# A change to a kernel

A Trainium2 kernel in raw Bass for eight cores. Each change is traced through the code before it is run; then its result is given, and at the end why.

## The inputs

From the reference program:

~~~python
D_MODEL = 1024
BATCH = 16
SEQ = 2048
DEPTH = 2
EPS = 1e-6
POOL_WINDOWS = (2, 4, 8, 16)
POOL_GROUPS = 4
POOL_DH = D_MODEL // 8
POOL_WIDTH = POOL_GROUPS * POOL_DH
CONV_WIDTH = D_MODEL // 2
CONV_K = 3
AB_IN = POOL_WIDTH + 3 * CONV_WIDTH
AB_OUT = POOL_WIDTH + CONV_WIDTH
SGU_CHUNK = 128
SGU_GROUPS = 4
SGU_DH = D_MODEL // 8
SGU_WIDTH = SGU_GROUPS * SGU_DH
SB_HEADS = 8
SB_DH = 64
SB_WIDTH = SB_HEADS * SB_DH
SB_BLOCK = 128
CD_IN = 2 * SGU_WIDTH + 3 * SB_WIDTH
CD_OUT = SGU_WIDTH + SB_WIDTH
D_FF = 4 * D_MODEL
N_AB = (DEPTH + 1) // 2
N_CD = DEPTH // 2
kernel_name = 'hybrid_pool_conv_sgu_stickbreak_trunk'
def setup_inputs(seed: int = 0) -> dict:
    key = jax.random.key(seed)
    ks = jax.random.split(key, 20)
    nrm = jax.random.normal
    f32 = jnp.float32
    res_scale = 1.0 / math.sqrt(2 * DEPTH)
    return {
        'x': nrm(ks[0], (BATCH, SEQ, D_MODEL), f32),
        'mix_norm_g': 1.0 + 0.01 * nrm(ks[1], (DEPTH, D_MODEL), f32),
        'mlp_norm_g': 1.0 + 0.01 * nrm(ks[2], (DEPTH, D_MODEL), f32),
        'ab_w_in': nrm(ks[3], (N_AB, D_MODEL, AB_IN), f32) * D_MODEL ** -0.5,
        'pool_w': nrm(ks[4], (N_AB, POOL_GROUPS, POOL_DH, POOL_DH), f32) * POOL_DH ** -0.5,
        'pool_scale': 1.0 + 0.02 * nrm(ks[5], (N_AB, POOL_GROUPS, POOL_DH), f32),
        'conv_w': nrm(ks[6], (N_AB, CONV_K, CONV_WIDTH), f32) * CONV_K ** -0.5,
        'conv_b': 0.01 * nrm(ks[7], (N_AB, CONV_WIDTH), f32),
        'ab_w_out': nrm(ks[8], (N_AB, AB_OUT, D_MODEL), f32) * AB_OUT ** -0.5 * res_scale,
        'cd_w_in': nrm(ks[9], (N_CD, D_MODEL, CD_IN), f32) * D_MODEL ** -0.5,
        'sgu_norm_g': 1.0 + 0.01 * nrm(ks[10], (N_CD, SGU_WIDTH), f32),
        'sgu_norm_b': 0.01 * nrm(ks[11], (N_CD, SGU_WIDTH), f32),
        'sgu_w': nrm(ks[12], (N_CD, SGU_GROUPS, SGU_CHUNK, SGU_CHUNK), f32) * SGU_CHUNK ** -0.5,
        'sgu_b': 1.0 + 0.01 * nrm(ks[13], (N_CD, SGU_GROUPS, SGU_CHUNK), f32),
        'cd_w_out': nrm(ks[14], (N_CD, CD_OUT, D_MODEL), f32) * CD_OUT ** -0.5 * res_scale,
        'mlp_w1': nrm(ks[15], (DEPTH, D_MODEL, D_FF), f32) * D_MODEL ** -0.5,
        'mlp_w2': nrm(ks[16], (DEPTH, D_FF, D_MODEL), f32) * D_FF ** -0.5 * res_scale,
        'final_norm_g': 1.0 + 0.01 * nrm(ks[17], (D_MODEL,), f32),
    }
~~~

## The kernel

This version passes the check below. Parts that the changes do not touch are left out, as marked.

~~~python
import contextlib
import numpy as np
import concourse.bass as bass
import concourse.mybir as mybir
from concourse.bass_utils import run_bass_kernel_spmd
F32 = mybir.dt.float32
BF16 = mybir.dt.bfloat16
AF = mybir.ActivationFunctionType
ALU = mybir.AluOpType
NCORES = 8
SEQ = 2048
D = 1024
NSEQ = 2
EPS = 1e-6
RING = 16
NEG = -30000.0
ENGS = ("pe", "act", "dve", "pool", "sp")
class LT:
    __slots__ = ("name", "w", "rs")
    def __init__(self, name):
        self.name = name
        self.w = None
        self.rs = []
class Op:
    __slots__ = ("eng", "fn", "waits", "dma", "chan", "val", "sig", "vc", "idx", "val2")
class Sched:
    def __init__(self, nc):
        self.nc = nc
        self.ops = {e: [] for e in ENGS}
        self.cur = {e: {} for e in ENGS}
        self.dma_gen = {}
    def alias(self, new_lts, old_lts):
        pend = []
        for t in old_lts:
            if t.w is not None:
                pend.append(t.w)
            pend.extend(t.rs)
        for t in new_lts:
            t.rs = list(t.rs) + pend
    def op(self, eng, fn, reads=(), writes=(), dma_key=None):
        o = Op()
        o.eng = eng
        o.fn = fn
        o.dma = dma_key is not None
        o.sig = o.dma
        o.idx = len(self.ops[eng])
        deps = []
        for t in reads:
            if t.w is not None:
                deps.append(t.w)
        for t in writes:
            if t.w is not None:
                deps.append(t.w)
            deps.extend(t.rs)
        cur = self.cur[eng]
        waits = []
        for d in deps:
            if (not d.dma) and (not o.dma) and d.eng == "pe" and eng == "pe":
                continue
            if cur.get(d.chan, -1) >= d.val:
                continue
            waits.append(d)
            d.sig = True
            for k, v in d.vc.items():
                if cur.get(k, -1) < v:
                    cur[k] = v
        best = {}
        for d in waits:
            if d.chan not in best or best[d.chan].val < d.val:
                best[d.chan] = d
        o.waits = list(best.values())
        if o.dma:
            g = self.dma_gen.get(dma_key, 0) + 1
            self.dma_gen[dma_key] = g
            o.chan = ("dma", dma_key)
            o.val = g
        else:
            o.chan = eng
            o.val = o.idx
        vc = dict(cur)
        vc[o.chan] = o.val
        o.vc = vc
        for t in reads:
            t.rs.append(o)
        for t in writes:
            t.w = o
            t.rs = []
        self.ops[eng].append(o)
        return o
    def emit(self, final_waits=()):
# ... lines 91 to 100 left out
        with contextlib.ExitStack() as st:
            esem = {e: st.enter_context(nc.semaphore("s_" + e)) for e in ENGS}
            dsem = {k: st.enter_context(nc.semaphore("d_%d" % i)) for i, k in enumerate(dma_keys)}
            block = st.enter_context(nc.Block())
            def semval(d):
                if d.dma:
                    return dsem[d.chan[1]], 16 * d.val
                return esem[d.eng], d.val2
# ... lines 109 to 125 left out
            block.tensor(run("pe"))
            block.scalar(run("act"))
            block.vector(run("dve"))
            block.gpsimd(run("pool"))
            block.sync(run("sp"))
HT = 1024
NT = 2
NS = 11
def _blk(W, col0):
    return np.ascontiguousarray(
        W[:, col0:col0 + 128].reshape(8, 128, 128).transpose(1, 0, 2)).reshape(128, 1024)
def _mov(W, col0):
    m = np.ascontiguousarray(
        W[:, col0:col0 + 512].reshape(8, 128, 512).transpose(1, 0, 2)).reshape(128, 4, 1024)
    return [np.ascontiguousarray(m[:, i]) for i in range(4)]
def _mlp_blocks(inp, l):
    w1 = inp["mlp_w1"][l]
    w2 = inp["mlp_w2"][l]
    out = []
    for q in range(4):
        for j in range(8):
            out.append(_blk(w1, (q * 8 + j) * 128))
        for c in range(8):
            out.append(_blk(w2[q * 1024:(q + 1) * 1024], c * 128))
    return out
def _prep_weights(inp):
# ... lines 152 to 168 left out
    blocks += _mov(w, 2048)
    assert len(blocks) == NB1
    w = inp["cd_w_out"][0]
    for c in range(8):
        blocks.append(_blk(w, c * 128))
    blocks += _mlp_blocks(inp, 1)
    wblk = np.ascontiguousarray(np.stack(blocks, 0)).astype(np.float32, copy=False)
    def col8(v):
        return v.reshape(8, 128).T
# ... lines 178 to 191 left out
    cf = np.concatenate([
        gv, rc.reshape(128, 64),
        np.tile(inp["sgu_norm_g"][0].reshape(1, 512), (128, 1)),
        np.tile(inp["sgu_norm_b"][0].reshape(1, 512), (128, 1)),
        np.tile(inp["sgu_b"][0].reshape(1, 512), (128, 1)),
# ... lines 197 to 204 left out
    tril = np.tile((j <= k).astype(np.float32), (1, 4))
    sg = np.concatenate([wT, tril], axis=1).astype(np.float32)
    return dict(wblk=wblk, cf=cf, cb=cb, sg=sg)
NB1 = 108
NB2 = 72
NBLK = NB1 + NB2
NCF = 1664
ZB = (0, 1, 2)
AVB = 3
NRMB = 4
NA = 4
WM = 0.4
WB = 0.6
WD2 = 112 + 32 * WB
WD1 = 32 * WM + WD2
LAG = 6
DB = (5, 6, 7)
class Builder:
    def __init__(self):
        nc = self.nc = bass.Bass("TRN2", target_bir_lowering=False)
        self.S = Sched(nc)
        self.xT = nc.dram_tensor("xT", [NSEQ, D, SEQ], F32, kind="ExternalInput").ap()
        self.wblk = nc.dram_tensor("wblk", [NBLK, 128, 1024], F32, kind="ExternalInput").ap()
        self.cf_d = nc.dram_tensor("cf", [128, NCF], F32, kind="ExternalInput").ap()
        self.cb_d = nc.dram_tensor("cb", [128, 768], F32, kind="ExternalInput").ap()
        self.sg_d = nc.dram_tensor("sg", [128, 1024], F32, kind="ExternalInput").ap()
        self.oT = nc.dram_tensor("oT", [NSEQ, D, SEQ], F32, kind="ExternalOutput").ap()
        self.hsp = nc.dram_tensor("hsp", [NSEQ, 2, 128, 8, HT], F32, kind="Internal").ap()
        self.wbf = nc.dram_tensor("wbf", [NBLK, 128, 1024], BF16, kind="Internal").ap()
        self.L_wbf = [None] * NBLK
        self.mixd = nc.dram_tensor("mixd", [NSEQ, 2, 128, 8, HT], BF16, kind="Internal").ap()
        self.off = 16512
        self.lim = 229344
        self.tick = 0
        self.seq = 0
        self.pend = []
        self.out_ops = []
        self.blk_next = 0
        self.blk_use = 0
        self.blk_done = 0
        self.copies = []
        self.bank_rr = 0
        self.ns = 0
        self.nsq = 0
        self.nms = 0
        self.nvb = 0
        self.nab = 0
        self.nacc = {}
        self.reserved = set()
        self.flip = 0
        self.seen = set()
        self._alloc()
    def sb(self, name, shape, dt, off=None):
        n = 1
        for s in shape[1:]:
            n *= s
        nbytes = n * (4 if dt == F32 else 2)
        nbytes = (nbytes + 31) // 32 * 32
        if off is None:
            off = self.off
            self.off += nbytes
            assert self.off <= self.lim, (name, self.off)
        return self.nc.alloc_sbuf_tensor_at(name, list(shape), dt, offset=off)
    def _alloc(self):
        nc = self.nc
        sb = self.sb
        self.hT = sb("hT", [128, 8, HT], F32)
        self.xn = sb("xn", [128, 8, HT], BF16)
        self.mix = sb("mix", [128, 8, HT], BF16)
        self.xnf = sb("xnf", [128, 8, HT // 2], F32, off=self.off - 32 * HT)
        self.mixf = sb("mixf", [128, 8, HT // 2], F32, off=self.off - 16 * HT)
        self.wring = sb("wring", [128, RING, 1024], BF16)
        self.kT_off = self.off
        self.kT = sb("kT", [128, 4, SEQ], BF16)
        self.V = sb("V", [128, 16, 512], BF16)
        self.qT = sb("qT", [128, 4, HT], BF16)
        self.cf = sb("cfs", [128, NCF], F32)
        self.cb = sb("cbs", [128, 768], BF16)
        self.wmt = sb("wmt", [128, 512], BF16)
        self.sq = [sb("sq%d" % i, [128, 512], F32) for i in range(2)]
        self.acc = [sb("acc%d" % i, [128, 512], F32) for i in range(2)]
        self.accb = [sb("accb%d" % i, [128, 512], BF16) for i in range(2)]
        self.st = [sb("st%d" % i, [128, 528], F32) for i in range(NS)]
        self.vb = [sb("vb%d" % i, [128, 512], BF16) for i in range(4)]
        self.st6 = sb("st6", [128, 4, 8], F32)
        self.hc = sb("hc", [128, 4, 2], F32)
        self.hp = sb("hp", [128, 4, 16], F32)
        self.R = [sb("R%d" % i, [128, 520], F32) for i in range(2)]
        self.A = [sb("A%d" % i, [128, 512], BF16) for i in range(NA)]
        self.AT = [sb("AT%d" % i, [128, 4, 512], BF16) for i in range(3)]
        self.cc = sb("cc", [128, 16], F32)
        self.one = sb("one", [128, 512], BF16)
        self.ones = self.one[:, 0:128]
        self.qp = [sb("qp%d" % i, [128, 512], BF16) for i in range(4)]
        self.sgst = sb("sgst", [128, 1024], F32, off=self.kT_off)
        self.ps = [nc.alloc_psum_tensor("ps%d" % i, [128, 1024], F32) for i in range(4)]
        self.L_bank = [LT("bank%d" % i) for i in range(8)]
        self.L_h = [[LT("h%d_%d" % (c, t)) for t in range(NT)] for c in range(8)]
        self.L_xn = [[LT("xn%d_%d" % (c, t)) for t in range(NT)] for c in range(8)]
        self.L_mix = [[LT("mix%d_%d" % (c, t)) for t in range(NT)] for c in range(8)]
        self.L_ring = [LT("ring%d" % i) for i in range(RING)]
        self.L_k = [[LT("k%d_%d" % (a, t)) for t in range(4)] for a in range(4)]
        self.L_V = [LT("V%d" % n) for n in range(16)]
        self.L_q = [[[LT("q%d%d%d" % (a, t, h)) for h in range(2)] for t in range(NT)] for a in range(4)]
        self.L_cf, self.L_cg, self.L_cb, self.L_wmt, self.L_ones = (LT(x) for x in ("cf", "cg", "cb", "wmt", "ones"))
        self.L_sq = [LT("sq%d" % i) for i in range(2)]
        self.L_acc = [LT("acc%d" % i) for i in range(2)]
        self.L_accb = [LT("accb%d" % i) for i in range(4)]
        self.L_st = [LT("st%d" % i) for i in range(NS)]
        self.L_vb = [LT("vb%d" % i) for i in range(4)]
        self.L_st6 = [LT("st6%d" % i) for i in range(4)]
        self.L_hc = [LT("hc%d" % i) for i in range(4)]
        self.L_hp = [LT("hp%d" % i) for i in range(4)]
        self.L_R = [LT("R%d" % i) for i in range(2)]
        self.L_A = [LT("A%d" % i) for i in range(NA)]
        self.L_AT = [[LT("AT%d%d" % (i, r)) for r in range(4)] for i in range(3)]
        self.L_cc = [LT("cc%d" % i) for i in range(16)]
        self.L_Rw = [LT("Rw%d" % i) for i in range(2)]
        self.L_qp = [LT("qp%d" % i) for i in range(4)]
        self.L_sgst = LT("sgst")
        self.L_hsp = [[[[LT("hsp") for t in range(NT)] for c in range(8)] for f in range(2)] for s in range(NSEQ)]
        self.L_md = [[[[LT("md") for t in range(NT)] for c in range(8)] for f in range(2)] for s in range(NSEQ)]
    def bank_ap(self, i):
        return self.ps[i // 2][:, (i % 2) * 512:(i % 2) * 512 + 512]
    def dbank(self):
        i = DB[self.bank_rr]
        self.bank_rr = (self.bank_rr + 1) % len(DB)
        return i
    def stile(self):
        while self.ns in self.reserved:
            self.ns = (self.ns + 1) % NS
        i = self.ns
        self.ns = (self.ns + 1) % NS
        return self.st[i], self.L_st[i]
    def nextab(self, more=False):
        i = self.nab
        if more and i >= 2:
            self.nab = (i + 1) % (2 + NA)
            return self.A[i - 2], self.L_A[i - 2]
        i %= 2
        self.nab = (i + 1) % (2 + NA if more else 2)
        return self.accb[i], self.L_accb[i]
    def later(self, d, fn, key=None):
        self.pend.append((self.tick + d, self.seq, key, fn))
        self.seq += 1
    def _run(self, item):
        self.pend.remove(item)
        item[3]()
    def step(self):
        self.tick += 1
        while True:
            due = [p for p in self.pend if p[0] <= self.tick]
            if not due:
                break
            self._run(min(due, key=lambda p: p[:2]))
    def need(self, key):
        while any(p[2] == key for p in self.pend):
            self._run(min(self.pend, key=lambda p: p[:2]))
    def copy_out(self, gb, b, slot):
        self.S.op("sp", lambda e: e.dma_start(out=self.wbf[b], in_=self.wring[:, slot, :]),
                  reads=[self.L_ring[slot]], writes=[self.L_wbf[b]], dma_key=("wb", slot))
    def prefetch(self, upto=None, after=()):
        while self.blk_next < min(self.blk_done + RING, len(self.blk_seq)) and (upto is None or self.blk_next < upto):
            gb = self.blk_next
            if gb == 2:
                self.S.op("pool", lambda e: e.dma_start(out=self.cb[:], in_=self.cb_d), reads=after,
                          writes=[self.L_cb], dma_key="cb")
            self.need(("cp", gb - RING))
            slot = gb % RING
            b = self.blk_seq[gb]
            L = self.L_ring[slot]
            if self.L_wbf[b] is None:
                self.S.op("pool", (lambda slot, b: (lambda e: e.dma_start(out=self.wring[:, slot, :], in_=self.wblk[b])))(slot, b),
                          reads=after, writes=[L], dma_key=("ring", slot))
                if gb >= RING and (b < NB1 or b % 2 or b in self.seen):
                    self.L_wbf[b] = LT("wbf")
                    self.copies.append((gb, b, slot))
                self.seen.add(b)
            else:
                self.S.op("sp", (lambda slot, b: (lambda e: e.dma_start(out=self.wring[:, slot, :], in_=self.wbf[b])))(slot, b),
                          reads=[self.L_wbf[b]], writes=[L], dma_key=("hring", slot))
            self.blk_next += 1
    def take(self, n):
        self.prefetch()
        gb = self.blk_use
        self.blk_use += n
        assert self.blk_use <= self.blk_next
        for i, x in enumerate([x for x in self.copies if x[0] < self.blk_use]):
            self.copies.remove(x)
            self.later(2 + i, (lambda x: (lambda: self.copy_out(*x)))(x), ("cp", x[0]))
        return [(gb + i) % RING for i in range(n)]
    def release(self, n=1):
        self.blk_done += n
        self.prefetch()
    def group(self, pairs, evac):
        bi = self.dbank()
        ap = self.bank_ap(bi)
        n = len(pairs)
        for i, (l, r, lts) in enumerate(pairs):
            self.S.op("pe", (lambda l, r, i: (lambda pe: pe.matmul(ap, lhsT=l, rhs=r, start=(i == 0), stop=(i == n - 1))))(l, r, i),
                      reads=lts, writes=[self.L_bank[bi]])
        evac(ap, self.L_bank[bi])
        self.step()
    def wgroup(self, slot, rhs, L_rhs, t, evac, order=range(8)):
        ts = slice(t * 512, (t + 1) * 512)
        self.group([(self.wring[:, slot, k * 128:(k + 1) * 128], rhs[:, k, ts], [self.L_ring[slot], L_rhs[k][t]])
                    for k in order], evac)
    def tgroup(self, slot0, n, evac):
        ns = slice(n * 128, (n + 1) * 128)
        self.group([(self.xn[:, k, ns], self.wring[:, slot0 + k // 2, (k % 2) * 512:(k % 2) * 512 + 512],
                     [self.L_ring[slot0 + k // 2], self.L_xn[k][n // 4]]) for k in range(8)], evac)
    def setup(self):
        S = self.S
        S.op("dve", lambda e: e.memset(self.one[:], 1.0), writes=[self.L_ones])
        for t in range(NT):
            for c in range(8):
                self.load_x(0, 0, c, t, t, ("sp", "act")[c % 2])
                if t == 0 and c == 1:
                    S.op("sp", lambda e: e.dma_start(out=self.cf[:, 0:128], in_=self.cf_d[:, 0:128]),
                         writes=[self.L_cf], dma_key="cf")
        for gb in range(RING):
            self.prefetch(gb + 1, [self.L_h[(1, 3, 5, 6, 7)[min(gb, 4)]][1]])
        S.op("sp", lambda e: e.dma_start(out=self.sgst[:], in_=self.sg_d), reads=[self.L_ring[5]],
             writes=[self.L_sgst], dma_key="sgst")
        S.op("sp", lambda e: e.dma_start(out=self.cf[:, 128:NCF], in_=self.cf_d[:, 128:NCF]),
             writes=[self.L_cg], dma_key="cg")
        S.alias([x for r in self.L_k for x in r], [self.L_sgst])
# ... lines 432 to 434 left out
    def setup_late(self):
        S = self.S
        S.op("pool", lambda e: e.tensor_tensor(out=self.wmt[:], in0=self.sgst[:, 0:512], in1=self.sgst[:, 512:1024],
                                               op=ALU.mult),
             reads=[self.L_sgst], writes=[self.L_wmt])
        S.alias([x for r in self.L_k for x in r], [self.L_sgst])
    def ph(self, t):
        return t ^ self.flip
    def load_x(self, s, f, c, t, p, eng="sp", after=()):
        tok = f * HT + t * 512
        self.S.op(eng, lambda e: e.dma_start(
            out=self.hT[:, c, p * 512:(p + 1) * 512], in_=self.xT[s, c * 128:(c + 1) * 128, tok:tok + 512]),
                  reads=after, writes=[self.L_h[c][p]], dma_key=("h", c, p))
    def load_h(self, s, f, c, t, p):
        ts = slice(t * 512, (t + 1) * 512)
        self.S.op("sp", lambda e: e.dma_start(out=self.hT[:, c, p * 512:(p + 1) * 512], in_=self.hsp[s, f, :, c, ts]),
                  reads=[self.L_hsp[s][f][c][t]], writes=[self.L_h[c][p]], dma_key=("h", c, p))
    def spill_h(self, s, f, c, t):
        p = self.ph(t)
        ts = slice(t * 512, (t + 1) * 512)
        self.S.op("sp", lambda e: e.dma_start(out=self.hsp[s, f, :, c, ts], in_=self.hT[:, c, p * 512:(p + 1) * 512]),
                  reads=[self.L_h[c][p]], writes=[self.L_hsp[s][f][c][t]], dma_key=("hs", c, t))
    def load_mix(self, s, f, t, dst=None, L_dst=None):
        ts = slice(t * 512, (t + 1) * 512)
        dst, L_dst = (self.mix, self.L_mix) if dst is None else (dst, L_dst)
        self.S.op("sp", lambda e: e.dma_start(out=dst[:, :, ts], in_=self.mixd[s, f, :, :, ts]),
                  reads=[self.L_md[s][f][c][t] for c in range(8)],
                  writes=[L_dst[c][t] for c in range(8)], dma_key=("mx", t))
    def load_next(self, nxt, c, t, p):
        if nxt is None:
            return
        kind, s, f = nxt
        if kind == 1:
            self.load_x(s, f, c, t, p)
        else:
            self.load_h(s, f, c, t, p)
    def norm_chunk(self, c, t, gcol, d=1, final=None, on_pe=False, src=None, lag=3, rate=2):
        S = self.S
# ... lines 473 to 476 left out
        def h_in(k):
            if src is not None:
                return src[k][0][:, 0:512], src[k][1]
            return self.hT[:, k, p * 512:(p + 1) * 512], self.L_h[k][p]
        def square():
# ... lines 482 to 492 left out
            hin, L_hin = h_in(c)
            S.op("act", lambda e: e.activation(out=out[:], in_=hin, func=AF.Square), reads=[L_hin], writes=[L_out])
            if on_pe:
                self.later(1, lambda: last(st, out, L_out, c == 0, c == 7), key)
            elif c > 0:
                a, L_a = self.acc[st], self.L_acc[st]
                res, L_res = (a, L_a) if c < 7 else self.nextab()
                S.op("pool", lambda e: e.tensor_tensor(out=res[:], in0=a[:], in1=out[:], op=ALU.add),
                     reads=[L_a, L_out], writes=[L_res])
                if c == 7:
                    self.later(lag, lambda: last(NRMB, res, L_res, True, True), key)
        def last(bi, ab, L_ab, start, stop):
            nb = self.bank_ap(bi)
# ... lines 506 to 510 left out
            L_nb = self.L_bank[bi]
            S.op("act", lambda e: e.activation(out=nb, in_=nb, func=AF.Ln, scale=1.0 / D, bias=self.cf[:, 60:61]),
                 reads=[L_nb, self.L_cf], writes=[L_nb])
            S.op("act", lambda e: e.activation(out=nb, in_=nb, func=AF.Exp, scale=-0.5), reads=[L_nb], writes=[L_nb])
            for k in range(8):
                self.later(1 + k // rate, (lambda k: (lambda: apply(k, nb, L_nb)))(k), key)
        def apply(k, ms, L_ms):
            g = self.cf[:, gcol + k:gcol + k + 1]
            hin, L_hin = h_in(k)
            rd = [L_hin, L_ms, self.L_cf]
            if final is None:
                S.op("dve", lambda e: e.scalar_tensor_tensor(
                    out=self.xn[:, k, ts], in0=hin, scalar=g, in1=ms, op0=ALU.mult, op1=ALU.mult),
                     reads=rd, writes=[self.L_xn[k][t]])
                if src is not None and k == 7:
                    self.reserved.clear()
                return
            s, f, nxt = final
            tok = f * HT + t * 512
            dst = self.oT[s, k * 128:(k + 1) * 128, tok:tok + 512]
            if t == 1 and nxt is not None and nxt[0] == 1:
                buf, L = (self.xnf, self.L_xn) if k < 4 else (self.mixf, self.L_mix)
                m = 2 * (k % 4)
# ... lines 534 to 547 left out
        else:
            self.later(d, square, key)
    def add_h(self, c, t):
        p = self.ph(t)
        h = self.hT[:, c, p * 512:(p + 1) * 512]
        def evac(ap, L):
            self.S.op("dve", lambda e: e.tensor_tensor(out=h, in0=ap, in1=h, op=ALU.add),
                      reads=[L, self.L_h[c][p]], writes=[self.L_h[c][p]])
        return evac
    def back(self, norm=None, before=None, order=range(8), src=None):
        slots = self.take(8)
        rhs, L_rhs = (self.mix, self.L_mix) if src is None else src
        for t in range(NT):
            if before is not None:
                before(t)
            for c in range(8):
                self.wgroup(slots[c], rhs, L_rhs, t, self.add_h(c, t), order)
                if norm is not None:
                    norm(c, t)
                if t == NT - 1:
                    self.release()
                yield 1 if norm is None else WB
    def mlp(self, gcol, norm, before_last=None, after_up=None):
        S = self.S
        for q in range(4):
            slots = self.take(8)
            if q == 3 and before_last is not None:
                before_last()
            for t in range(NT):
                self.need(("xn", t))
                ts = slice(t * 512, (t + 1) * 512)
                for j in range(8):
                    def evac(ap, L, j=j, t=t, ts=ts):
                        r, L_r = self.stile()
                        S.op("act", lambda e: e.activation(out=r[:, 0:512], in_=ap, func=AF.Relu),
                             reads=[L], writes=[L_r])
                        if j % 2:
                            S.op("dve", lambda e: e.tensor_tensor(out=self.mix[:, j, ts], in0=r[:, 0:512],
                                                                  in1=r[:, 0:512], op=ALU.mult),
                                 reads=[L_r], writes=[self.L_mix[j][t]])
                        else:
                            S.op("act", lambda e: e.activation(out=self.mix[:, j, ts], in_=r[:, 0:512], func=AF.Square),
                                 reads=[L_r], writes=[self.L_mix[j][t]])
                    self.wgroup(slots[j], self.xn, self.L_xn, t, evac)
                    if t == NT - 1:
                        self.release()
                    if q == 3 and j == 7 and after_up is not None:
                        after_up(t)
                    yield 1
            last = q == 3
            yield from self.back(norm if last else None)
    def mixer0(self, s, f, first):
        S = self.S
# ... lines 601 to 605 left out
        if True:
            if True:
                for t, i in order:
                    self.need(("xn", t))
                    ts = slice(t * 512, (t + 1) * 512)
                    head = f == 0 and t == 0
                    sl = slots[4 * i:4 * i + 4]
                    xb, L_xb = self.stile()
# ... lines 614 to 621 left out
                    if head:
                        S.op("pool", (lambda u: (lambda e: e.memset(u[:, 0:2], 0.0)))(u), writes=[L_u])
                        S.op("pool", (lambda a: (lambda e: e.memset(a[:, 0:16], 0.0)))(a), writes=[L_a])
                    else:
                        S.op("pool", (lambda u, i: (lambda e: e.tensor_copy(out=u[:, 0:2], in_=self.hc[:, i, :])))(u, i),
                             reads=[self.L_hc[i]], writes=[L_u])
                        S.op("pool", (lambda a, g: (lambda e: e.tensor_copy(out=a[:, 0:16], in_=self.hp[:, g, :])))(a, g),
                             reads=[self.L_hp[g]], writes=[L_a])
                    def ev_xb(ap, L, xb=xb, L_xb=L_xb):
                        S.op("act", lambda e: e.activation(out=xb[:, 0:512], in_=ap, func=AF.Copy),
                             reads=[L], writes=[L_xb])
                    def ev_gc(ap, L, xb=xb, L_xb=L_xb, u=u, L_u=L_u, y=y, L_y=L_y, i=i, w0=w0, w1=w1, w2=w2, bb=bb):
                        S.op("dve", lambda e: e.tensor_tensor(out=u[:, 2:514], in0=ap, in1=xb[:, 0:512], op=ALU.mult),
                             reads=[L, L_xb], writes=[L_u])
                        S.op("dve", lambda e: e.tensor_scalar(out=y[:, 0:512], in0=u[:, 2:514], scalar1=w2, scalar2=bb,
                                                              op0=ALU.mult, op1=ALU.add),
                             reads=[L_u, self.L_cf], writes=[L_y])
                        S.op("dve", lambda e: e.scalar_tensor_tensor(out=y[:, 0:512], in0=u[:, 1:513], scalar=w1,
                                                                     in1=y[:, 0:512], op0=ALU.mult, op1=ALU.add),
                             reads=[L_u, L_y, self.L_cf], writes=[L_y])
                        S.op("dve", lambda e: e.scalar_tensor_tensor(out=y[:, 0:512], in0=u[:, 0:512], scalar=w0,
                                                                     in1=y[:, 0:512], op0=ALU.mult, op1=ALU.add),
                             reads=[L_u, L_y, self.L_cf], writes=[L_y])
                        S.op("pool", lambda e: e.tensor_copy(out=self.hc[:, i, :], in_=u[:, 512:514]),
                             reads=[L_u], writes=[self.L_hc[i]])
                    def ev_a(ap, L, a=a, L_a=L_a, s1=s1, L_s1=L_s1, s2=s2, L_s2=L_s2, g=g, head=head, t=t, ts=ts):
                        S.op("act", lambda e: e.activation(out=a[:, 16:528], in_=ap, func=AF.Copy),
                             reads=[L], writes=[L_a])
                        src, L_src, d, lo = a, L_a, 1, 0
                        for k in range(g + 1):
                            dst, L_dst = ((s1, L_s1), (s2, L_s2))[k % 2]
                            lo += d
                            S.op("pool", (lambda src, dst, d, lo: (lambda e: e.tensor_tensor(
                                out=dst[:, lo:528], in0=src[:, lo:528], in1=src[:, lo - d:528 - d], op=ALU.add)))(src, dst, d, lo),
                                 reads=[L_src], writes=[L_dst])
                            src, L_src = dst, L_dst
                            d *= 2
                        S.op("pool", lambda e: e.tensor_copy(out=self.hp[:, g, :], in_=a[:, 512:528]),
                             reads=[L_a], writes=[self.L_hp[g]])
                        tmp, L_tmp = (s2, L_s2) if src is s1 else (s1, L_s1)
# ... lines 662 to 665 left out
                        def pooled():
# ... lines 667 to 670 left out
                            S.op("dve", lambda e: e.scalar_tensor_tensor(
                                out=pb[:, :], in0=src[:, 16:528], scalar=1.0 / wdw, in1=a[:, 16:528],
                                op0=ALU.mult, op1=ALU.subtract),
                                 reads=[L_src, L_a], writes=[L_pb])
                            if head:
                                S.op("dve", lambda e: e.tensor_tensor(out=pb[:, 0:16], in0=tmp[:, 0:16], in1=a[:, 16:32],
                                                                      op=ALU.subtract),
                                     reads=[L_tmp, L_a], writes=[L_pb])
                        def poolmm():
                            bi = self.dbank()
                            bap = self.bank_ap(bi)
                            S.op("pe", lambda pe: pe.matmul(bap, lhsT=self.cb[:, 256 + g * 128:384 + g * 128], rhs=pb[:, :],
                                                            start=True, stop=True),
                                 reads=[self.L_cb, L_pb], writes=[self.L_bank[bi]])
                            S.op("act", lambda e: e.activation(out=self.mix[:, g, ts], in_=bap, func=AF.Copy,
                                                               scale=cf[:, 40 + g:41 + g]),
                                 reads=[self.L_bank[bi], self.L_cf], writes=[self.L_mix[g][t]])
                        self.later(3, pooled, ("m0", t))
                        self.later(8, poolmm, ("m0", t))
                    def ev_gb(ap, L, y=y, L_y=L_y, i=i, t=t, ts=ts):
                        S.op("dve", lambda e: e.tensor_tensor(out=self.mix[:, 4 + i, ts], in0=ap, in1=y[:, 0:512],
                                                              op=ALU.mult),
                             reads=[L, L_y], writes=[self.L_mix[4 + i][t]])
                    for slot, ev in zip(sl, (ev_xb, ev_gc, ev_a, ev_gb)):
                        self.wgroup(slot, self.xn, self.L_xn, t, ev)
                        if t == NT - 1:
                            self.release()
                        yield WM
    def d1a(self, s, f, normed):
        if not normed:
            for t in range(NT):
                for c in range(8):
                    self.norm_chunk(c, t, 0, c, on_pe=True)
                self.need(("xn", t))
            self.later(24, self.setup_late)
        self.need(("xs", 0))
        yield from self.mixer0(s, f, not normed)
        yield from self.back(lambda c, t: self.norm_chunk(c, t, 8, int(c < 7)), before=lambda t: self.need(("m0", t)),
                             order=(4, 3, 5, 2, 6, 1, 7, 0))
        def fin(c, t):
            self.norm_chunk(c, t, 16, int(c < 7))
            self.spill_h(s, f, c, t)
        yield from self.mlp(8, fin)
    def p1(self, s, f, nxt):
        S = self.S
        cf = self.cf
        gbc, bbc, bsb = cf[:, 128:640], cf[:, 640:1152], cf[:, 1152:1664]
        def sgu_b(n, vt, L_vt, vnb, L_vnb):
            t = n // 4
            ns = slice(n * 128, (n + 1) * 128)
            bj = self.dbank()
            bap = self.bank_ap(bj)
            def fn(pe):
                ins = None
                for g in range(4):
                    ins = pe.matmul(bap[:, g * 128:(g + 1) * 128], lhsT=vnb[:, g * 128:(g + 1) * 128],
                                    rhs=self.wmt[:, g * 128:(g + 1) * 128], start=True, stop=True,
                                    skip_group_check=True)
                return ins
            S.op("pe", fn, reads=[L_vnb, self.L_wmt], writes=[self.L_bank[bj]])
            S.op("dve", lambda e: e.tensor_tensor(out=vt[:, 0:512], in0=bap, in1=bsb, op=ALU.add),
                 reads=[self.L_bank[bj], self.L_cg], writes=[L_vt])
            S.op("dve", lambda e: e.tensor_tensor(
                out=self.mix[:, 0:4, ns], in0=vt[:, 0:512].rearrange("p (g t) -> p g t", g=4), in1=self.mix[:, 0:4, ns],
                op=ALU.mult),
                 reads=[L_vt] + [self.L_mix[g][t] for g in range(4)],
                 writes=[self.L_mix[g][t] for g in range(4)])
            if n % 4 == 3:
                ts = slice(t * 512, (t + 1) * 512)
                S.op("sp", lambda e: e.dma_start(out=self.mixd[s, f, :, 0:4, ts], in_=self.mix[:, 0:4, ts]),
                     reads=[self.L_mix[g][t] for g in range(4)], writes=[self.L_md[s][f][g][t] for g in range(4)],
                     dma_key=("cs", t))
                if t == 0 and nxt[0] == 2:
                    self.load_mix(nxt[1], nxt[2], 0)
        def ev_v(ap, L, n):
# ... lines 746 to 749 left out
            st6, L_st6 = self.st6, self.L_st6[vi]
            S.op("act", lambda e: e.activation(out=vt[:, 0:512], in_=ap, func=AF.Gelu),
                 reads=[L], writes=[L_vt])
            S.op("dve", lambda e: e.bn_stats(out=st6[:, vi, 0:6], in_=vt[:, 0:512]), reads=[L_vt], writes=[L_st6])
            S.op("dve", lambda e: e.bn_aggr(out=st6[:, vi, 6:8], in_=st6[:, vi, 0:6]), reads=[L_st6], writes=[L_st6])
            S.op("dve", lambda e: e.tensor_scalar(out=st6[:, vi, 7:8], in0=st6[:, vi, 7:8], scalar1=EPS,
                                                  scalar2=None, op0=ALU.add), reads=[L_st6], writes=[L_st6])
            S.op("pool", lambda e: e.tensor_tensor(out=st6[:, vi, 7:8], in0=st6[:, vi, 7:8], in1=cf[:, 61:62],
                                                   op=ALU.pow), reads=[L_st6, self.L_cf], writes=[L_st6])
            def norm2():
                S.op("dve", lambda e: e.tensor_scalar(out=vt[:, 0:512], in0=vt[:, 0:512], scalar1=st6[:, vi, 6:7],
                                                      scalar2=st6[:, vi, 7:8], op0=ALU.subtract, op1=ALU.mult),
                     reads=[L_vt, L_st6], writes=[L_vt])
                S.op("pool", lambda e: e.tensor_tensor(out=vt[:, 0:512], in0=vt[:, 0:512], in1=gbc, op=ALU.mult),
                     reads=[L_vt, self.L_cg], writes=[L_vt])
                S.op("pool", lambda e: e.tensor_tensor(out=vnb[:], in0=vt[:, 0:512], in1=bbc, op=ALU.add),
                     reads=[L_vt, self.L_cg], writes=[L_vnb])
            self.later(2, norm2, "sgu")
            self.later(8, lambda: sgu_b(n, vt, L_vt, vnb, L_vnb), "sgu")
        def ev_u(ap, L, g, t):
            S.op("act", lambda e: e.activation(out=self.mix[:, g, t * 512:(t + 1) * 512], in_=ap, func=AF.Gelu),
                 reads=[L], writes=[self.L_mix[g][t]])
        def ev_q(ap, L, a, t):
            S.op("act", lambda e: e.activation(out=self.qT[:, a, t * 512:(t + 1) * 512], in_=ap, func=AF.Copy, scale=0.125),
                 reads=[L], writes=self.L_q[a][t])
        def ev_k(ap, L, a, t):
            tq = 2 * f + t
            S.op("act", lambda e: e.activation(out=self.kT[:, a, tq * 512:(tq + 1) * 512], in_=ap, func=AF.Copy),
                 reads=[L], writes=[self.L_k[a][tq]])
        def ev_V(ap, L, n):
            S.op("act", lambda e: e.activation(out=self.V[:, 8 * f + n, :], in_=ap, func=AF.Copy),
                 reads=[L], writes=[self.L_V[8 * f + n]])
        def run(slot, ev, j, t):
            self.wgroup(slot, self.xn, self.L_xn, t, lambda ap, L: ev(ap, L, j, t))
# ... lines 784 to 805 left out
        for t in range(NT):
# ... lines 807 to 809 left out
            for a in range(4):
# ... lines 811 to 815 left out
                self.tgroup(slots[4], n, lambda ap, L: ev_V(ap, L, n))
                if t == 0 and a == 3:
                    self.need("sgu")
                    if nxt[0] == 2:
# ... lines 820 to 822 left out
    def d2(self, s, f, nxt, src=None):
        S = self.S
        yield from self.back(lambda c, t: self.norm_chunk(c, t, 24, int(c < 7)), src=src)
        def fin(c, t):
            if nxt is None and t == 1:
                self.norm_chunk(c, t, 32, int(c < 7), final=(s, f, nxt), on_pe=True)
            else:
                self.norm_chunk(c, t, 32, int(c < 7), final=(s, f, nxt), lag=2 if t else 3)
        def after_up(t):
            if nxt is not None and nxt[0] == 2:
                self.load_mix(nxt[1], nxt[2], t, self.xn, self.L_xn)
        def stage():
# ... lines 835 to 844 left out
            for c in range(8):
                self.norm_chunk(c, 0, 0, 7 + c, src=src, lag=3, rate=1)
        yield from self.mlp(24, fin, stage if nxt is not None and nxt[0] == 1 else None, after_up)
        if nxt is None:
            self.need(("xn", 0))
# ... lines 850 to 854 left out
    def attention(self, s, f):
        S = self.S
# ... lines 857 to 860 left out
        N = len(items)
        def info(n):
            t, a, kc, h, r = items[n]
            Tq = 2 * f + t
            pi = (4 * t + a) % 2
            diag = kc == Tq
            return t, Tq, a, kc, h, r, diag, (r + 1) * 128 if diag else 512, pi * 2 + h, pi * 8 + h * 4 + r
        def load_q(n):
            t, Tq, a, kc, h, r, diag, w, qi, j = info(n)
            ts = slice(t * 512, (t + 1) * 512)
            hp = slice(h * 64, (h + 1) * 64)
            if diag and r == 0:
                S.op("dve", lambda e: e.tensor_copy(out=self.qp[qi][hp, :], in_=self.qT[hp, a, ts]),
                     reads=[self.L_q[a][t][h]], writes=[self.L_qp[qi]])
                S.op("pool", lambda e: e.memset(self.cc[:, j:j + 4], 1.0), writes=self.L_cc[j:j + 4])
        def st1(n):
            t, Tq, a, kc, h, r, diag, w, qi, j = info(n)
            zb = ZB[n % 3]
            zp = self.bank_ap(zb)
            def zmm(pe):
                ins = pe.matmul(zp[:, 0:w], lhsT=self.qp[qi][:, r * 128:(r + 1) * 128],
                                rhs=self.kT[:, a, kc * 512:kc * 512 + w],
                                start=True, stop=not diag, skip_group_check=True)
                if diag:
                    ins = pe.matmul(zp[:, w - 128:w], lhsT=ident, rhs=negm, start=False, stop=True,
                                    skip_group_check=True)
                return ins
            S.op("pe", zmm, reads=[self.L_k[a][kc], self.L_qp[qi], self.L_cb], writes=[self.L_bank[zb]])
            S.op("act", lambda e: e.activation(out=zp[:, 0:w], in_=zp[:, 0:w], func=AF.Sigmoid, scale=-1.0),
                 reads=[self.L_bank[zb]], writes=[self.L_bank[zb]])
        def st2(n):
            t, Tq, a, kc, h, r, diag, w, qi, j = info(n)
            zb = ZB[n % 3]
            zp = self.bank_ap(zb)
            R, L_R = self.R[n % 2], self.L_R[n % 2]
            S.op("dve", lambda e: e.tensor_tensor_scan(
                out=R[:, 0:w][:, ::-1], data0=zp[:, 0:w][:, ::-1], data1=self.one[:, 0:w],
                initial=self.cc[:, j:j + 1], op0=ALU.mult, op1=ALU.min),
                 reads=[self.L_bank[zb], self.L_cc[j], self.L_ones], writes=[L_R])
            S.op("act", lambda e: e.activation(out=R[:, w:w + 1], in_=self.cc[:, j:j + 1], func=AF.Copy),
                 reads=[self.L_cc[j]], writes=[self.L_Rw[n % 2]])
        def st3(n):
            t, Tq, a, kc, h, r, diag, w, qi, j = info(n)
            R, L_R = self.R[n % 2], self.L_R[n % 2]
            A, L_A = self.A[n % NA], self.L_A[n % NA]
            if kc > 0:
                S.op("pool", lambda e: e.tensor_copy(out=self.cc[:, j:j + 1], in_=R[:, 0:1]),
                     reads=[L_R], writes=[self.L_cc[j]])
            S.op("pool", lambda e: e.tensor_tensor(out=A[:, 0:w], in0=R[:, 1:w + 1], in1=R[:, 0:w], op=ALU.subtract),
                 reads=[L_R, self.L_Rw[n % 2]], writes=[L_A])
            ai = (n // 4) % 3
            nb = w // 128
            S.op("sp", lambda e: e.dma_start_transpose(
                out=self.AT[ai][:, 0:nb, r * 128:(r + 1) * 128], in_=A[:, 0:w]),
                 reads=[L_A], writes=[self.L_AT[ai][r]], dma_key=("at", ai, r))
        def st4(n):
            t, Tq, a, kc, h, r, diag, w, qi, j = info(n)
            if h == 0 or r < 3:
                return
            ts = slice(t * 512, (t + 1) * 512)
            avp = self.bank_ap(AVB)
            ai = ((n // 4 - 1) % 3, (n // 4) % 3)
            def avmm(pe):
                ins = None
                for b in range(4):
                    c0 = b * 128 if diag else 0
                    for i in range(2):
                        ins = pe.matmul(avp[i * 64:(i + 1) * 64, c0:512],
                                        lhsT=self.V[:, kc * 4 + b, a * 128 + i * 64:a * 128 + (i + 1) * 64],
                                        rhs=self.AT[ai[i]][:, b, c0:512], start=diag and b == 0,
                                        stop=kc == 0 and b == 3, skip_group_check=True)
                return ins
            S.op("pe", avmm, reads=[self.L_V[kc * 4 + b] for b in range(4)] + self.L_AT[ai[0]] + self.L_AT[ai[1]],
                 writes=[self.L_bank[AVB]])
            if kc == 0:
                S.op("act", lambda e: e.activation(out=self.qT[:, a, ts], in_=avp[:, :], func=AF.Copy),
                     reads=[self.L_bank[AVB]], writes=self.L_q[a][t])
                S.op("sp", lambda e: e.dma_start(out=self.mixd[s, f, :, 4 + a, ts], in_=self.qT[:, a, ts]),
                     reads=self.L_q[a][t], writes=[self.L_md[s][f][4 + a][t]], dma_key=("ds", a, t))
        def pre():
            load_q(0)
            load_q(1)
        def slot(n):
            if n + 2 < N:
                load_q(n + 2)
            if 0 <= n - LAG < N:
                st4(n - LAG)
            if 0 <= n - 2 < N:
                st3(n - 2)
            if 0 <= n - 1 < N:
                st2(n - 1)
            if n < N:
                st1(n)
        return N + LAG, slot, pre
    def build(self):
        segs = [(1, 0, 0), (1, 0, 1), (2, 0, 0), (1, 1, 0), (1, 1, 1), (2, 0, 1), (2, 1, 0), (2, 1, 1)]
        self.blk_seq = []
        for kind, s, f in segs:
            self.blk_seq += list(range(NB1)) if kind == 1 else list(range(NB1, NBLK))
        nxt = dict(zip(segs, segs[1:] + [None]))
        self.setup()
        def window(gens, total, att, part=0.97):
            n, done, k = 0, 0, 0
            if att is not None:
                n, slot, pre = self.attention(*att)
                pre()
            for gen in gens:
                for w in gen:
                    done += w
                    while k < n and k < n * done / (part * total):
                        slot(k)
                        k += 1
            assert k == n, (k, n, done)
        A, B = 0, 1
        window([self.d1a(A, 0, False), self.p1(A, 0, nxt[(1, A, 0)])], 1, None)
        window([self.d1a(A, 1, True)], WD1, (A, 0))
        window([self.p1(A, 1, nxt[(1, A, 1)])], 1, None)
        window([self.d2(A, 0, nxt[(2, A, 0)]), self.d1a(B, 0, True)], WD1 + WD2, (A, 1))
        window([self.p1(B, 0, nxt[(1, B, 0)])], 1, None)
        window([self.d1a(B, 1, True)], WD1, (B, 0))
        window([self.p1(B, 1, nxt[(1, B, 1)])], 1, None)
        window([self.d2(A, 1, nxt[(2, A, 1)]), self.d2(B, 0, nxt[(2, B, 0)], (self.xn, self.L_xn))], 2 * WD2, (B, 1), 0.9)
        window([self.d2(B, 1, None, (self.xn, self.L_xn))], 1, None)
        assert self.blk_use == len(self.blk_seq)
        self.S.emit(final_waits=self.out_ops)
        return self.nc
_CACHE = {}
# ... lines 988 to 1005 left out
~~~

## The check

Each version is built for the chip and then run in the instruction-level simulator with its race detector on. The run must end, and the outputs must be finite and agree with the reference within bounds. A version can fail by a data race, a semaphore race, a deadlock, NaN or inf, wrong values, a read of memory that it has not written, or a refusal by the build. The simulator fills memory that was never written with NaN and refuses most reads of bytes that still belong to an earlier tile.

## Change 1, to the kernel above

~~~diff
--- before.py
+++ after.py
@@ -252,7 +252,6 @@
         self.nacc = {}
         self.reserved = set()
         self.flip = 0
-        self.seen = set()
         self._alloc()
     def sb(self, name, shape, dt, off=None):
         n = 1
@@ -319,7 +318,7 @@
         self.L_A = [LT("A%d" % i) for i in range(NA)]
         self.L_AT = [[LT("AT%d%d" % (i, r)) for r in range(4)] for i in range(3)]
         self.L_cc = [LT("cc%d" % i) for i in range(16)]
-        self.L_Rw = [LT("Rw%d" % i) for i in range(2)]
+        self.L_Ac = [LT("Ac%d" % i) for i in range(NA)]
         self.L_qp = [LT("qp%d" % i) for i in range(4)]
         self.L_sgst = LT("sgst")
         self.L_hsp = [[[[LT("hsp") for t in range(NT)] for c in range(8)] for f in range(2)] for s in range(NSEQ)]
@@ -363,6 +362,10 @@
     def copy_out(self, gb, b, slot):
         self.S.op("sp", lambda e: e.dma_start(out=self.wbf[b], in_=self.wring[:, slot, :]),
                   reads=[self.L_ring[slot]], writes=[self.L_wbf[b]], dma_key=("wb", slot))
+    def cast_out(self, b):
+        self.L_wbf[b] = LT("wbf")
+        self.S.op("pool", lambda e: e.dma_start(out=self.wbf[b], in_=self.wblk[b]), writes=[self.L_wbf[b]],
+                  dma_key=("cast", b % 4))
     def prefetch(self, upto=None, after=()):
         while self.blk_next < min(self.blk_done + RING, len(self.blk_seq)) and (upto is None or self.blk_next < upto):
             gb = self.blk_next
@@ -376,10 +379,9 @@
             if self.L_wbf[b] is None:
                 self.S.op("pool", (lambda slot, b: (lambda e: e.dma_start(out=self.wring[:, slot, :], in_=self.wblk[b])))(slot, b),
                           reads=after, writes=[L], dma_key=("ring", slot))
-                if gb >= RING and (b < NB1 or b % 2 or b in self.seen):
+                if gb >= RING:
                     self.L_wbf[b] = LT("wbf")
                     self.copies.append((gb, b, slot))
-                self.seen.add(b)
             else:
                 self.S.op("sp", (lambda slot, b: (lambda e: e.dma_start(out=self.wring[:, slot, :], in_=self.wbf[b])))(slot, b),
                           reads=[self.L_wbf[b]], writes=[L], dma_key=("hring", slot))
@@ -703,6 +705,9 @@
                     self.norm_chunk(c, t, 0, c, on_pe=True)
                 self.need(("xn", t))
             self.later(24, self.setup_late)
+        if (s, f) == (0, 1):
+            for i in range(NB2):
+                self.later(32 + 2 * i, (lambda b: (lambda: self.cast_out(b)))(NB1 + i))
         self.need(("xs", 0))
         yield from self.mixer0(s, f, not normed)
         yield from self.back(lambda c, t: self.norm_chunk(c, t, 8, int(c < 7)), before=lambda t: self.need(("m0", t)),
@@ -897,22 +902,24 @@
                 out=R[:, 0:w][:, ::-1], data0=zp[:, 0:w][:, ::-1], data1=self.one[:, 0:w],
                 initial=self.cc[:, j:j + 1], op0=ALU.mult, op1=ALU.min),
                  reads=[self.L_bank[zb], self.L_cc[j], self.L_ones], writes=[L_R])
-            S.op("act", lambda e: e.activation(out=R[:, w:w + 1], in_=self.cc[:, j:j + 1], func=AF.Copy),
-                 reads=[self.L_cc[j]], writes=[self.L_Rw[n % 2]])
         def st3(n):
             t, Tq, a, kc, h, r, diag, w, qi, j = info(n)
             R, L_R = self.R[n % 2], self.L_R[n % 2]
             A, L_A = self.A[n % NA], self.L_A[n % NA]
+            L_Ac = self.L_Ac[n % NA]
+            S.op("pool", lambda e: e.tensor_tensor(out=A[:, 0:w - 1], in0=R[:, 1:w], in1=R[:, 0:w - 1], op=ALU.subtract),
+                 reads=[L_R], writes=[L_A])
+            S.op("act", lambda e: e.activation(out=A[:, w - 1:w], in_=R[:, w - 1:w], func=AF.Identity, scale=-1.0,
+                                               bias=self.cc[:, j:j + 1]),
+                 reads=[L_R, self.L_cc[j]], writes=[L_Ac])
             if kc > 0:
-                S.op("pool", lambda e: e.tensor_copy(out=self.cc[:, j:j + 1], in_=R[:, 0:1]),
+                S.op("act", lambda e: e.activation(out=self.cc[:, j:j + 1], in_=R[:, 0:1], func=AF.Copy),
                      reads=[L_R], writes=[self.L_cc[j]])
-            S.op("pool", lambda e: e.tensor_tensor(out=A[:, 0:w], in0=R[:, 1:w + 1], in1=R[:, 0:w], op=ALU.subtract),
-                 reads=[L_R, self.L_Rw[n % 2]], writes=[L_A])
             ai = (n // 4) % 3
             nb = w // 128
             S.op("sp", lambda e: e.dma_start_transpose(
                 out=self.AT[ai][:, 0:nb, r * 128:(r + 1) * 128], in_=A[:, 0:w]),
-                 reads=[L_A], writes=[self.L_AT[ai][r]], dma_key=("at", ai, r))
+                 reads=[L_A, L_Ac], writes=[self.L_AT[ai][r]], dma_key=("at", ai, r))
         def st4(n):
             t, Tq, a, kc, h, r, diag, w, qi, j = info(n)
             if h == 0 or r < 3:
@@ -945,12 +952,12 @@
                 load_q(n + 2)
             if 0 <= n - LAG < N:
                 st4(n - LAG)
+            if n < N:
+                st1(n)
             if 0 <= n - 2 < N:
                 st3(n - 2)
             if 0 <= n - 1 < N:
                 st2(n - 1)
-            if n < N:
-                st1(n)
         return N + LAG, slot, pre
     def build(self):
         segs = [(1, 0, 0), (1, 0, 1), (2, 0, 0), (1, 1, 0), (1, 1, 1), (2, 0, 1), (2, 1, 0), (2, 1, 1)]
~~~

### Trace

1. The diff in order:
- `self.seen` is removed.
- `L_Rw` (2 tokens) gives way to `L_Ac` (NA = 4 tokens).
- New `cast_out(b)`: a Pool DMA from `wblk[b]` (F32) to `wbf[b]` (BF16), with a fresh `L_wbf[b]` and semaphore key `("cast", b % 4)`.
- `prefetch`: the copy-out condition becomes `gb >= RING`.
- `d1a` with (s, f) = (0, 1): 72 `later` entries with delays 32, 34, ..., 174.
- `st2`: the ACT copy into `R[:, w:w+1]` is gone.
- `st3`: Pool writes `A[:, 0:w-1]`; ACT writes `A[:, w-1:w]` from R and `cc`; ACT, not Pool, writes `cc`; the transpose reads `L_A` and `L_Ac`.
- `slot`: `st1(n)` moves ahead of `st3(n-2)` and `st2(n-1)`.

2. `self.seen`: its printed uses are the initialiser, the condition and the `add`, and all three go. `L_Rw` was used by the old `st2` and `st3`, both edited. No stale name remains in the printed lines.

3. Is column w-1 numerically the same? Before, `R[w] = cc` and `A[w-1] = R[w] - R[w-1]`. Now Identity gives `-1.0 * R[w-1] + cc[j]`, the same difference. Pool covers columns 0..w-2: 127 columns for w = 128 and 511 for w = 512. The transpose reads 0..w-1, all written. ACT takes a [128,1] bias and may write bf16 to SBUF. The Trainium skill page "ScalarE: Activation LUTs" gives func(scale*in + bias), with identity a filler function of every table set.

4. Who orders the A bytes? For n = 0, w = 128: Pool writes 0..126 under `L_A[0]`, ACT writes 127 under `L_Ac[0]`, and the transpose waits for both. At n = 4 the slot A[0] returns. Pool's `writes=[L_A]` waits for transpose 0, which itself waited for ACT's column, so a wider Pool write over column 127 is ordered. ACT's `writes=[L_Ac]` also waits for transpose 0. The split closes inside attention.

5. `nextab(more=True)` also hands out A under `L_A` alone; its callers are in left-out lines. If they are the `on_pe` norms, the first uses are in the opening window. PE reads those tiles, and ACT later waits on many newer PE results before attention starts, so ACT's `L_Ac` write is behind them by `vc`. After attention, a new writer of `L_A` waits for the transpose, which followed the ACT column. Nothing printed opens a race here.

6. The `cc` chain: `st2(n)` on DVE reads `cc[j]`; in `st3(n)` the ACT bias reads it and is put in `L_cc[j].rs`; the ACT copy then writes it. `op` skips waits only for PE to PE and for what `cur` already covers, so ACT is ordered after its own read and DVE's. The next chunk of the same j is 8 items later, and its `st2` waits for the ACT write. Could `load_q` set `cc[j]` to 1.0 before the old `st3` is placed? The smallest pair is f = 0, t = 0 with 8 items, so the same `pi` returns 16 items later. `load_q(16)` is placed in slot 14, while `st3(7)` is in slot 9. The order holds.

7. R: `st3(n)` in slot n+2 reads `R[n%2]` on Pool and ACT; `st2(n+2)` in slot n+3 overwrites it and waits for `L_R.rs`. In slot 5, `st3(3)` uses R[1], `st2(4)` writes R[0], and R[0]'s readers from `st3(2)` were registered in slot 4. Good.

8. The moved `st1`: slot 3 has `st1(3)` write ZB[0]. `st2(0)`, the reader of that bank, was placed in slot 1 and is in `L_bank.rs`. `st4(n-6)` uses bank 3. In slot 5, `st1(5)` uses bank 2 and `st2(4)` reads bank 1. The last trips have n >= N, skip `st1` and drain the rest. Every dependency points to an earlier recorded op, so no wait cycle forms.

9. Do the casts exist before their readers? `d1a(A,1)` makes 32 mixer groups, 16 from `back` and 4*(16+16) = 128 from `mlp`, so 176 steps. The last cast has delay 174. Segment 1 covers gb 108..215, and block 108 for kind 2 is gb 216. `d1a` consumes 16+8+64 = 88 blocks, so `blk_done` = 196 at its end and `blk_next` is at most 212. The first prefetch of 216 comes in `p1(A,1)`, after all casts. `L_wbf[b]` is then not None, so SP loads from `wbf` and waits on the cast op. `need` may run casts earlier, which is harmless. The bytes have a writer.

10. Legality: the DMA changes dtype and is issued from Pool. The skill page "DMA: Bandwidth & Descriptors" allows a cast only from GpSimd, so this is fine. `gb >= RING` changes nothing for b < 108, and b >= 108 never reaches that branch now.

11. The cast semaphores. Which waits separate two casts of one key? b = 108 has key 0, g = 1; b = 112 has key 0, g = 2; the last, b = 176, has g = 18. `cast_out` has no reads, and `writes=[self.L_wbf[b]]` names a token created one line earlier, with `w` None and `rs` empty. So `deps` is empty and no cast waits for any other DMA. Do Pool's other waits cover it? `cur["pool"]` can learn `("dma", ("cast", 0))` only through an op that read a cast, and the first such op is SP's load of gb 216, after all 72 casts. So up to 18 DMAs per key may be in flight with no order between them.

12. The waiter: `semval` returns `16 * d.val`, so SP's load of block 108 waits for sem >= 16, block 112 for >= 32, and so on. Each DMA adds 16 in pieces from separate SDMA engines. The same DMA page says two in-flight DMAs sharing one semaphore let a wait pass on the later one's increments, and that completion is not FIFO. So sem >= 16 can be met by parts of casts 1, 2 or 3, while part of `wbf[108]` is unwritten.

13. Do the old keys have the same looseness? `("ring", slot)`, `("h", c, p)` and `("at", ai, r)` rewrite the same token, so the second waits for the first. `("wb", slot)` is separated by the ring refill, which waits for the copy-out's read. Those are ordered by real waits; the cast key is the odd one. Roughly eight groups lie between two casts of one key, so values are probably right in simulated time, but elapsed time is not an order. Part of `emit` and `run` is left out; the printed `op` records no such wait.

14. Weighing: the attention edits close on `L_Ac`, `L_R` and `L_cc`, and the casts' placement closes on the block count. The one open place is the four shared cast semaphores, where SP's waits from gb 216 on can be met by increments of different DMAs. A detector that follows semaphore order should name this before any value differs. The doubt is whether it treats DMAs of one Pool queue as completing in order. The forecast is a semaphore race on a `("cast", k)` key.

Verdict before the run: it fails with a semaphore race (chance of passing: 29 in 100).

### Result

The version failed with a semaphore race.

~~~text
SemaphoreRace: SP (I-33600) waits for semaphore $198 d_93 >= 16, which can be met by Pool (I-29887) (incremented it to 16) and also by Pool (I-30280) (incremented it to 288): on hardware the wait may pass after either.
~~~

## Trying a fix

Steps 11 and 12 found this fault. `d_93` is a `("cast", k)` semaphore: the awaited 16 is that key's first cast, Pool I-29887, and 288 = 16 * 18 is its eighteenth, I-30280. Each cast must wait for its key's previous one; 72 separate semaphores could exhaust the supply.

~~~diff
--- before.py
+++ after.py
@@ -320,4 +320,5 @@
         self.L_cc = [LT("cc%d" % i) for i in range(16)]
         self.L_Ac = [LT("Ac%d" % i) for i in range(NA)]
+        self.L_cast = [LT("cast%d" % i) for i in range(4)]
         self.L_qp = [LT("qp%d" % i) for i in range(4)]
         self.L_sgst = LT("sgst")
@@ -365,5 +366,6 @@
     def cast_out(self, b):
         self.L_wbf[b] = LT("wbf")
-        self.S.op("pool", lambda e: e.dma_start(out=self.wbf[b], in_=self.wblk[b]), writes=[self.L_wbf[b]],
+        self.S.op("pool", lambda e: e.dma_start(out=self.wbf[b], in_=self.wblk[b]),
+                  writes=[self.L_wbf[b], self.L_cast[b % 4]],
                   dma_key=("cast", b % 4))
     def prefetch(self, upto=None, after=()):
~~~

The shared token makes Pool wait for the full count of the previous cast before it issues the next one on that key. SP's wait for 16 * g is then met by cast g alone, and later increments follow the counted ones. No semaphore or SBUF byte is added. The new Pool waits point only to earlier casts, which wait for nothing later, so no cycle forms. The remaining risk is a second fault in the attention edits that this race hid. Chance of passing: 88 in 100.

The patched version passed the check.

The run confirms the ordering: with `self.L_cast[b % 4]` no race is reported; it was not run on a chip. The patch cures the fault, since each cast now waits for the full count of its key's previous one. It gives up the overlap of same-key casts, and Pool work queued behind a waiting cast waits too. That 72 semaphores could exhaust the supply was not tried. The printed lines show no other place to mend.

## Why change 1 failed

The rule: a semaphore that several DMAs share tells its waiter what has landed only if each DMA that the wait does not count is ordered after the wait, or after the increments that the wait counts. The skill page "DMA: Bandwidth & Descriptors" supports it.

Before the change there were no `cast_out` DMAs: only `copy_out` wrote `wbf`, and the ring refill between two copies of one slot kept their increments apart.

A chip could be harmed by the same page's mechanism: SP could load a `wbf` block before all of it has landed. How often is unknown; not run.

The trace in hindsight. The forecast was right, and by the true cause. Steps 11 and 12 decided it, and both hold. Steps 6 and 9 lean partly on left-out lines, the item order of `attention` and the `take` in `mixer0`; step 5 guesses at the callers of `nextab(more=True)`. The result settles step 14's doubt for SP's wait here: the detector does not take the shared Pool queue as ordering the increments of these casts. The patched version keeps the attention edits unchanged, so the closings of steps 3 to 8 agree with its pass.

To carry over. When a change adds DMAs that share a semaphore key, check that each later one is really ordered after every wait that does not count it, or after the increments which that wait counts; waiting for the previous DMA of that key is one way. A dependency token created fresh for each DMA does not order those DMAs among themselves, and the shared Pool queue does not order their increments.
